# Split the layer-0 query head norm and rotary embedding into two half-width passes, with renumbered head-norm stages shared by ScalarE and VectorE

A Trainium2 kernel in raw Bass, reviewed for correctness before it was run.

## The reference

~~~python
import jax, jax.numpy as jnp
from jax import lax
import numpy as np
D_MODEL = 1024
BATCH = 1
SEQ = 256
DEPTH = 2
HEAD_DIM = 64
ROPE_THETA = 10000.0
NORM_EPS = 1e-6
GMLP_GROUPS = 4
GMLP_WIDTH = GMLP_GROUPS * HEAD_DIM
GMLP_CHUNK = 128
DIL_CONFIGS = ((128, 1), (512, 4), (2048, 16))
DIL_HEADS_PER_GROUP = 4
DIL_HEADS = DIL_HEADS_PER_GROUP * len(DIL_CONFIGS)
DIL_WIDTH = DIL_HEADS * HEAD_DIM
DIL_OUT_WIDTH = DIL_HEADS_PER_GROUP * HEAD_DIM
EVEN_IN = 2 * GMLP_WIDTH + 3 * DIL_WIDTH
EVEN_OUT = GMLP_WIDTH + DIL_OUT_WIDTH
MOBA_HEADS = 12
MOBA_WIDTH = MOBA_HEADS * HEAD_DIM
MOBA_BLOCK = 256
MOBA_TOPK = 3
MOBA_Q_CHUNK = 16
CONV_WIDTH = 256
CONV_TAPS = 3
ODD_IN = 3 * MOBA_WIDTH + 3 * CONV_WIDTH
ODD_OUT = MOBA_WIDTH + CONV_WIDTH
D_FF = 2816
N_EXPERTS = 8
TOP_K = 2
D_FF_EXPERT = 3584
N_EVEN = (DEPTH + 1) // 2
N_ODD = DEPTH // 2
kernel_name = "hybrid_gmlp_dilated_moba_shortconv_moe"
def rms_norm(x, g):
    xf = x.astype(jnp.float32)
    y = xf * lax.rsqrt(jnp.mean(xf * xf, axis=-1, keepdims=True) + NORM_EPS)
    return (y * g.astype(jnp.float32)).astype(x.dtype)
def rope_tables(seq):
    inv = 1.0 / (ROPE_THETA ** (jnp.arange(0, HEAD_DIM, 2, dtype=jnp.float32) / HEAD_DIM))
    ang = jnp.arange(seq, dtype=jnp.float32)[:, None] * inv[None, :]
    ang = jnp.concatenate([ang, ang], axis=-1)
    return jnp.cos(ang)[:, None, :], jnp.sin(ang)[:, None, :]
def apply_rope(x, cos, sin):
    xf = x.astype(jnp.float32)
    half = HEAD_DIM // 2
    rot = jnp.concatenate([-xf[..., half:], xf[..., :half]], axis=-1)
    return (xf * cos + rot * sin).astype(x.dtype)
def prep_qk(q, k, gq, gk, cos, sin):
    return apply_rope(rms_norm(q, gq), cos, sin), apply_rope(rms_norm(k, gk), cos, sin)
def swiglu(h, wg, wu, wd):
    return (jax.nn.silu(h @ wg) * (h @ wu)) @ wd
def gmlp_spatial_gating(z, v_gain, ws, bs):
    b, s, _ = z.shape
    z = jax.nn.gelu(z)
    u, v = z[..., :GMLP_WIDTH], z[..., GMLP_WIDTH:]
    v = rms_norm(v.reshape(b, s, GMLP_GROUPS, HEAD_DIM), v_gain.reshape(GMLP_GROUPS, HEAD_DIM))
    v = v.reshape(b, s // GMLP_CHUNK, GMLP_CHUNK, GMLP_GROUPS, HEAD_DIM)
    causal = jnp.tril(jnp.ones((GMLP_CHUNK, GMLP_CHUNK), dtype=bool))
    w = jnp.where(causal[None], ws, jnp.zeros_like(ws))
    y = jnp.einsum('gij,bcjgd->bcigd', w, v) + jnp.swapaxes(bs, 0, 1)[:, :, None]
    return u * y.reshape(b, s, GMLP_WIDTH)
def banded_causal_attention(q, k, v, band):
    n, L, h, dh = q.shape
    nb = -(-L // band)
    pad = nb * band - L
    def blocks(t):
        return jnp.pad(t, ((0, 0), (0, pad), (0, 0), (0, 0))).reshape(n, nb, band, h, dh)
    def with_prev(t):
        prev = jnp.pad(t[:, :-1], ((0, 0), (1, 0), (0, 0), (0, 0), (0, 0)))
        return jnp.concatenate([prev, t], axis=2)
    qb, kw, vw = blocks(q), with_prev(blocks(k)), with_prev(blocks(v))
    sc = jnp.einsum('nbqhd,nbkhd->nbhqk', qb, kw, preferred_element_type=jnp.float32) * (HEAD_DIM ** -0.5)
    qi = jnp.arange(band)[:, None] + band
    kj = jnp.arange(2 * band)[None, :]
    dist = qi - kj
    blk = jnp.arange(nb)[:, None, None]
    mask = (dist >= 0) & (dist <= band) & (blk * band - band + kj >= 0)
    sc = jnp.where(mask[None, :, None], sc, -jnp.inf)
    m = jnp.max(sc, axis=-1, keepdims=True)
    p = jnp.exp(sc - m)
    l = jnp.sum(p, axis=-1, keepdims=True)
    o = jnp.einsum('nbhqk,nbkhd->nbhqd', p, vw.astype(jnp.float32)) / l
    lse = (m + jnp.log(l))[..., 0]
    o = o.transpose(0, 1, 3, 2, 4).reshape(n, nb * band, h, dh)[:, :L]
    lse = lse.transpose(0, 1, 3, 2).reshape(n, nb * band, h)[:, :L]
    return o, lse
def to_strided(t, dil):
    b, s, h, dh = t.shape
    return t.reshape(b, s // dil, dil, h, dh).transpose(0, 2, 1, 3, 4).reshape(b * dil, s // dil, h, dh)
def from_strided(t, b, dil):
    rest = t.shape[2:]
    L = t.shape[1]
    t = t.reshape((b, dil, L) + rest)
    t = jnp.moveaxis(t, 1, 2)
    return t.reshape((b, L * dil) + rest)
def dilated_attention(q, k, v):
    b = q.shape[0]
    outs, lses = [], []
    for g, (window, dil) in enumerate(DIL_CONFIGS):
        hs = slice(g * DIL_HEADS_PER_GROUP, (g + 1) * DIL_HEADS_PER_GROUP)
        o, lse = banded_causal_attention(to_strided(q[:, :, hs], dil), to_strided(k[:, :, hs], dil),
                                         to_strided(v[:, :, hs], dil), window // dil)
        outs.append(from_strided(o, b, dil))
        lses.append(from_strided(lse, b, dil))
    w = jax.nn.softmax(jnp.stack(lses, axis=0), axis=0)
    return jnp.sum(w[..., None] * jnp.stack(outs, axis=0), axis=0)
def moba_attention(q, k, v):
    b, s, h, dh = q.shape
    q, k, v = (t.transpose(0, 2, 1, 3) for t in (q, k, v))
    nblk = -(-s // MOBA_BLOCK)
    pad = nblk * MOBA_BLOCK - s
    kb = jnp.pad(k, ((0, 0), (0, 0), (0, pad), (0, 0))).reshape(b, h, nblk, MOBA_BLOCK, dh)
    vb = jnp.pad(v, ((0, 0), (0, 0), (0, pad), (0, 0))).reshape(b, h, nblk, MOBA_BLOCK, dh)
    kmean = jnp.mean(kb.astype(jnp.float32), axis=3)
    pos = jnp.arange(s)
    own = pos // MOBA_BLOCK
    gate = jnp.einsum('bhsd,bhnd->bhsn', q.astype(jnp.float32), kmean)
    fully_past = jnp.arange(nblk)[None, :] < own[:, None]
    gate = jnp.where(fully_past, gate, -jnp.inf)
    top_val, top_idx = lax.top_k(gate, min(MOBA_TOPK, nblk))
    idx = jnp.concatenate([top_idx.astype(jnp.int32),
                           jnp.broadcast_to(own[None, None, :, None], (b, h, s, 1)).astype(jnp.int32)], axis=-1)
    valid = jnp.concatenate([jnp.isfinite(top_val), jnp.ones((b, h, s, 1), dtype=bool)], axis=-1)
    nc = s // MOBA_Q_CHUNK
    def chunks(t):
        return jnp.moveaxis(t.reshape((b, h, nc, MOBA_Q_CHUNK) + t.shape[3:]), 2, 0)
    bi = jnp.arange(b)[:, None, None, None]
    hi = jnp.arange(h)[None, :, None, None]
    offs = jnp.arange(MOBA_BLOCK)
    def attend(args):
        qc, ic, vc, pc = args
        kg = kb[bi, hi, ic]
        vg = vb[bi, hi, ic]
        sc = jnp.einsum('bhqd,bhqjnd->bhqjn', qc, kg, preferred_element_type=jnp.float32) * (HEAD_DIM ** -0.5)
        kpos = ic[..., None] * MOBA_BLOCK + offs
        mask = vc[..., None] & (kpos <= pc[None, None, :, None, None])
        sc = jnp.where(mask, sc, -jnp.inf)
        shp = sc.shape
        p = jax.nn.softmax(sc.reshape(shp[:3] + (-1,)), axis=-1).reshape(shp)
        return jnp.einsum('bhqjn,bhqjnd->bhqd', p, vg.astype(jnp.float32))
    out = lax.map(attend, (chunks(q), chunks(idx), chunks(valid), pos.reshape(nc, MOBA_Q_CHUNK)))
    out = jnp.moveaxis(out, 0, 2).reshape(b, h, s, dh)
    return out.transpose(0, 2, 1, 3)
def short_conv_mixer(bg, cg, xz, w):
    z = cg * xz
    s = z.shape[1]
    zp = jnp.pad(z, ((0, 0), (CONV_TAPS - 1, 0), (0, 0)))
    y = sum(w[t] * zp[:, t:t + s] for t in range(CONV_TAPS))
    return bg * y
def moe_swiglu(h, router_w, wg, wu, wd):
    logits = jnp.einsum('bsd,de->bse', h, router_w, preferred_element_type=jnp.float32)
    top_val, top_idx = lax.top_k(logits, TOP_K)
    gates = jax.nn.softmax(top_val, axis=-1)
    gate = jnp.einsum('bske,bsk->bse', jax.nn.one_hot(top_idx, N_EXPERTS, dtype=jnp.float32), gates).astype(h.dtype)
    out = jnp.zeros_like(h)
    for e in range(N_EXPERTS):
        out = out + gate[..., e:e + 1] * swiglu(h, wg[e], wu[e], wd[e])
    return out
def setup_inputs(seed: int = 0) -> dict:
    key = jax.random.key(seed)
    ks = jax.random.split(key, 22)
    def nrm(k, shape, scale):
        return jax.random.normal(k, shape, jnp.float32) * scale
    def gain(k, shape):
        return 1.0 + 0.02 * jax.random.normal(k, shape, jnp.float32)
    ne, no = N_EVEN, N_ODD
    return {
        'x': nrm(ks[0], (BATCH, SEQ, D_MODEL), 1.0),
        'norm_mix': gain(ks[1], (DEPTH, D_MODEL)),
        'norm_ffn': gain(ks[2], (DEPTH, D_MODEL)),
        'w_in_ab': nrm(ks[3], (ne, D_MODEL, EVEN_IN), D_MODEL ** -0.5),
        'gmlp_v_gain': gain(ks[4], (ne, GMLP_WIDTH)),
        'gmlp_ws': nrm(ks[5], (ne, GMLP_GROUPS, GMLP_CHUNK, GMLP_CHUNK), GMLP_CHUNK ** -0.5),
        'gmlp_bs': 1.0 + 0.1 * jax.random.normal(ks[6], (ne, GMLP_GROUPS, GMLP_CHUNK), jnp.float32),
        'dil_q_gain': gain(ks[7], (ne, HEAD_DIM)),
        'dil_k_gain': gain(ks[8], (ne, HEAD_DIM)),
        'w_out_ab': nrm(ks[9], (ne, EVEN_OUT, D_MODEL), EVEN_OUT ** -0.5),
        'ffn_w_gate': nrm(ks[10], (ne, D_MODEL, D_FF), D_MODEL ** -0.5),
        'ffn_w_up': nrm(ks[11], (ne, D_MODEL, D_FF), D_MODEL ** -0.5),
        'ffn_w_down': nrm(ks[12], (ne, D_FF, D_MODEL), D_FF ** -0.5),
        'w_in_cd': nrm(ks[13], (no, D_MODEL, ODD_IN), D_MODEL ** -0.5),
        'moba_q_gain': gain(ks[14], (no, HEAD_DIM)),
        'moba_k_gain': gain(ks[15], (no, HEAD_DIM)),
        'conv_w': nrm(ks[16], (no, CONV_TAPS, CONV_WIDTH), CONV_TAPS ** -0.5),
        'w_out_cd': nrm(ks[17], (no, ODD_OUT, D_MODEL), ODD_OUT ** -0.5),
        'router_w': nrm(ks[18], (no, D_MODEL, N_EXPERTS), D_MODEL ** -0.5),
        'moe_w_gate': nrm(ks[19], (no, N_EXPERTS, D_MODEL, D_FF_EXPERT), D_MODEL ** -0.5),
        'moe_w_up': nrm(ks[20], (no, N_EXPERTS, D_MODEL, D_FF_EXPERT), D_MODEL ** -0.5),
        'moe_w_down': nrm(ks[21], (no, N_EXPERTS, D_FF_EXPERT, D_MODEL), D_FF_EXPERT ** -0.5),
    }
def reference(x, norm_mix, norm_ffn, w_in_ab, gmlp_v_gain, gmlp_ws, gmlp_bs, dil_q_gain, dil_k_gain,
              w_out_ab, ffn_w_gate, ffn_w_up, ffn_w_down, w_in_cd, moba_q_gain, moba_k_gain, conv_w,
              w_out_cd, router_w, moe_w_gate, moe_w_up, moe_w_down):
    b, s, _ = x.shape
    cos, sin = rope_tables(s)
    for layer in range(DEPTH):
        i = layer // 2
        h = rms_norm(x, norm_mix[layer])
        if layer % 2 == 0:
            p = h @ w_in_ab[i]
            o1 = 2 * GMLP_WIDTH
            o2 = o1 + DIL_WIDTH
            o3 = o2 + DIL_WIDTH
            a_out = gmlp_spatial_gating(p[..., :o1], gmlp_v_gain[i], gmlp_ws[i], gmlp_bs[i])
            q = p[..., o1:o2].reshape(b, s, DIL_HEADS, HEAD_DIM)
            k = p[..., o2:o3].reshape(b, s, DIL_HEADS, HEAD_DIM)
            v = p[..., o3:].reshape(b, s, DIL_HEADS, HEAD_DIM)
            q, k = prep_qk(q, k, dil_q_gain[i], dil_k_gain[i], cos, sin)
            b_out = dilated_attention(q, k, v).reshape(b, s, DIL_OUT_WIDTH).astype(h.dtype)
            x = x + jnp.concatenate([a_out, b_out], axis=-1) @ w_out_ab[i]
            x = x + swiglu(rms_norm(x, norm_ffn[layer]), ffn_w_gate[i], ffn_w_up[i], ffn_w_down[i])
        else:
            p = h @ w_in_cd[i]
            o1 = MOBA_WIDTH
            o2 = 2 * MOBA_WIDTH
            o3 = 3 * MOBA_WIDTH
            o4 = o3 + CONV_WIDTH
            o5 = o4 + CONV_WIDTH
            q = p[..., :o1].reshape(b, s, MOBA_HEADS, HEAD_DIM)
            k = p[..., o1:o2].reshape(b, s, MOBA_HEADS, HEAD_DIM)
            v = p[..., o2:o3].reshape(b, s, MOBA_HEADS, HEAD_DIM)
            q, k = prep_qk(q, k, moba_q_gain[i], moba_k_gain[i], cos, sin)
            c_out = moba_attention(q, k, v).reshape(b, s, MOBA_WIDTH).astype(h.dtype)
            d_out = short_conv_mixer(p[..., o3:o4], p[..., o4:o5], p[..., o5:], conv_w[i])
            x = x + jnp.concatenate([c_out, d_out], axis=-1) @ w_out_cd[i]
            x = x + moe_swiglu(rms_norm(x, norm_ffn[layer]), router_w[i], moe_w_gate[i], moe_w_up[i], moe_w_down[i])
    return x
_drawn_inputs = setup_inputs
def setup_inputs(seed=0):
    import zlib
    import numpy as np
    out = dict(_drawn_inputs(seed))
    spreads = {}
    factors = {'gmlp_v_gain': 3.596,
     'dil_q_gain': 3.278,
     'dil_k_gain': 4.932,
     'moba_q_gain': 8.0,
     'moba_k_gain': 8.0}
    for name, (base, spread) in spreads.items():
        noise = np.random.default_rng([zlib.crc32(name.encode()), seed]).standard_normal(out[name].shape)
        drawn = base * np.exp(spread * noise) if base else spread * noise
        out[name] = __import__('jax').numpy.asarray(drawn.astype(out[name].dtype))
    for name, factor in factors.items():
        out[name] = (out[name] * factor).astype(out[name].dtype)
    return out
~~~

## The kernel before

This version passed the check below.

Parts that the change does not touch are left out, as marked.

~~~python
from contextlib import ExitStack
import numpy as np
import concourse.bass as bass
from concourse import mybir
F32 = mybir.dt.float32
F32R = mybir.dt.float32r
BF16 = mybir.dt.bfloat16
I32 = mybir.dt.int32
ACT = mybir.ActivationFunctionType
ALU = mybir.AluOpType
AX = mybir.AxisListType
P = 128
SEQ, D = 256, 1024
TT = SEQ // P
KD = D // P
HD = 64
HH = HD // 2
GW = 256
GG = 4
HEADS = 12
QW = HEADS * HD
CW = 256
FF = 2816
FE = 3584
NE = 8
EPS = 1e-6
QSCALE = HD ** -0.5
NEG = -1e30
RING = 7
TILE = 4096
UNIT = 1024
SPLITS = 4
AHEAD = 2
SLAB = 512
PHASE, FFN_PHASE = 32, -64
SHIFT_COLS = SEQ + 8
SLABS = FE // SLAB
JOB_TILES = 3 * SLABS
JOB_UNITS = JOB_TILES * TILE // UNIT
JOBS_MAX = NE + 3
JCOLS = JOBS_MAX + 1
C_ID, C_IOTA, C_UP, C_ONE = 0, 128, 256, 384
C_COS, C_SIN, C_LT = 512, 640, 768
C_TOK = C_LT + 64
C_SPARE = C_TOK + 2
C_QUAD = C_SPARE + 1
C_COLS = C_QUAD + 1
QUADS, QROWS = 4, 32
QD = D // QUADS
EMPTY = 1024
M_DIL0, M_DIL1, M_CAUSAL = 0, 384, 1152
M_COLS = M_CAUSAL + 256
R_MIX, R_FFN, R_BS, R_CONV = 0, 16, 32, 36
R_ROWS = R_CONV + 6
B_DQ, B_DK, B_MQ, B_MK, B_GV = 0, 64, 128, 192, 256
# ... lines 56 to 85 left out
def weight_stream(w_in_ab, w_out_ab, ffn_g, ffn_u, ffn_d, w_in_cd, w_out_cd):
# ... lines 87 to 125 left out
    first["moe"] = len(units)
    return tiles, units, first, widths
def decoder_trunk(nc, x, norm_mix, norm_ffn, w_in_ab, gmlp_v_gain, gmlp_ws, gmlp_bs, dil_q_gain, dil_k_gain,
                  w_out_ab, ffn_w_gate, ffn_w_up, ffn_w_down, w_in_cd, moba_q_gain, moba_k_gain, conv_w,
# ... lines 130 to 132 left out
    U_MOE, T_MOE = len(units), len(tiles)
# ... lines 134 to 137 left out
    with ExitStack() as ctx:
        base = (nc.sbuf_base + 31) // 32 * 32
        place = [base]
        def at(name, shape, dt, offset):
            return nc.alloc_sbuf_tensor_at(name, [P, *shape], dt, offset=offset)
        def keep(name, shape, dt=F32):
            size = int(np.prod(shape)) * (2 if dt == BF16 else 4)
            t = at(name, shape, dt, place[0])
            place[0] += (size + 31) // 32 * 32
            return t
        raw = keep("raw_ring", [RING, TILE])
        wh = keep("w_hi", [SPLITS, UNIT], F32R)
# ... lines 150 to 179 left out
        uv = at("p_uv", [TT, 2 * GW], F32, R1 + 18432)
        tmp = at("rope_tmp", [2, QW // 2], F32, R1 + 22528)
        squares = at("head_squares", [TT, QW // 2], F32, R1 + 18432)
        A_SLOT = (first["out_ab_tile"] - 2) % RING
        qT = at("qT", [6, SEQ], F32, base + A_SLOT * TILE * 4)
        kT = at("kT", [6, SEQ], F32, base + A_SLOT * TILE * 4 + 6144)
        cat_ab = at("cat_ab", [TT, 512], F32, R0 + 12288)
        probs = [at(f"probs{n}", [384], F32, R1 + 1536 * n) for n in range(4)]
# ... lines 188 to 190 left out
        C_SLOT = (T_MOE - 1) % RING
        c_qT = at("c_qT", [6, SEQ], F32, base + C_SLOT * TILE * 4)
        c_kT = at("c_kT", [6, SEQ], F32, base + C_SLOT * TILE * 4 + 6144)
        c_probs = [at("c_probs0", [512], F32, R1), at("c_probs1", [512], F32, R1 + 2048),
                   at("c_probs2", [512], F32, base + C_SLOT * TILE * 4 + 12288),
                   at("c_probs3", [512], F32, base + C_SLOT * TILE * 4 + 14336)]
        c_probs_t = at("c_probs_T", [2, 512], F32, R1 + 4096)
        c_rope = at("c_rope", [2, QW // 2], F32, R1 + 18432)
# ... lines 199 to 231 left out
        x_rows = nc.dram_tensor("x_quarter_rows", (SEQ * QUADS, QD), F32, kind="Internal").ap()
        slots = nc.dram_tensor("slot_table", (P * JCOLS, 2), F32, kind="Internal").ap()
        sums = nc.dram_tensor("row_sums", (SEQ + P, D), F32, kind="Internal").ap()
        ps = ctx.enter_context(nc.psum_tensor("psum", [P, 8, 512], F32))
        ident = cst[:, C_ID:C_ID + P]
        def sem(name):
            return ctx.enter_context(nc.semaphore(name))
# ... lines 239 to 257 left out
        xt_done, xt_hi, xt_lo = sem("xt_done"), sem("xt_hi"), sem("xt_lo")
        proj_act = sem("proj_act")
        sq_ready, sq_used = sem("squares_ready"), sem("squares_used")
        head_ms, head_std, head_rstd = sem("head_ms"), sem("head_std"), sem("head_rstd")
        q_roped, k_roped = sem("q_roped"), sem("k_roped")
        k0_roped, k1_roped = sem("k0_roped"), sem("k1_roped")
        gv_ms, gv_std, gv_rstd, gv_ready = sem("gv_ms"), sem("gv_std"), sem("gv_rstd"), sem("gv_ready")
# ... lines 265 to 298 left out
        SS, MS, SD, RS = 0, 2, 4, 6
        HSS, HMS, HSD, HRS, HN = 16, 72, 128, 184, 56
        MX, NM, LS, RL = 240, 264, 288, 312
        def head_sums(at_, which, t):
            c = at_ + 8 + (which * TT + t) * HEADS
            return small[:, c:c + HEADS]
        T_SEL, T_RANK, T_GATE, T_LG, T_MX, T_DIFF, T_EXP, T_G1, T_G2, T_DEN = 0, 16, 32, 48, 64, 80, 82, 84, 86, 88
        T_TMP, T_POS, T_OVER, T_OIDX, T_W, T_Q, T_JP = 96, 112, 136, 144, 152, 176, 192
        T_STOK, T_SGATE, T_F, T_CMP, T_CMP2 = 208, 220, 240, 256, 384
        T_PAIR, T_ROW, T_GSLOT, T_SROW = 448, 456, 516, 517
        T_QUADS, T_SLOTS = T_CMP, T_CMP2
        T_WASTE = T_QUADS + QUADS * 2 * JCOLS
        def bank(b, cols=512):
            return ps[:, b, 0:cols]
        def raw_unit(u):
            t, r0, n, c0, w = units[u]
            _, nrow, ncol = tiles[t]
            full = raw[:, t % RING, 0:nrow * ncol].rearrange("p (k f) -> p k f", f=ncol)
            return full[:, r0:r0 + n, c0:c0 + w]
        def part(buf, u, w):
            return buf[:, u % SPLITS, :].rearrange("p (k f) -> p k f", f=w)
        def split_hi(act, u):
            if u >= U_MOE:
                return
            t, _, _, _, w = units[u]
            if u < 3:
# ... lines 325 to 330 left out
        def split_lo(dve, u):
            if u >= U_MOE:
                return
            w = units[u][4]
            dve.wait_ge(hi_ready, u + 1)
            dve.tensor_tensor(part(wl, u, w), raw_unit(u), part(wh, u, w).bitcast(F32),
                              ALU.subtract).then_inc(lo_ready, 1)
        def moe_raw(i, q):
            return raw[:, i % RING, q * UNIT:(q + 1) * UNIT]
        def moe_split_hi(act, j, v):
            i, q = divmod(v, TILE // UNIT)
# ... lines 342 to 345 left out
            act.activation(wh[:, v % SPLITS, :], moe_raw(i, q), ACT.Copy).then_inc(hi_ready, 1)
        def moe_split_lo(dve, j, v):
            i, q = divmod(v, TILE // UNIT)
            dve.wait_ge(hi_ready, j * JOB_UNITS + (U_MOE + v + 1))
            dve.tensor_tensor(wl[:, v % SPLITS, :], moe_raw(i, q), wh[:, v % SPLITS, :].bitcast(F32),
                              ALU.subtract).then_inc(lo_ready, 1)
        job_steps = [("g", 0), ("u", 0), ("g", 1), ("u", 1)]
        for i in range(2, SLABS):
            job_steps += [("g", i), ("u", i), ("d", i - 2)]
        job_steps += [("d", SLABS - 2), ("d", SLABS - 1)]
        TURNS = (SLABS + 1) // 2
        heads_of = [(n // 4, [g * 4 + n % 4 for g in range(3)]) for n in range(8)]
        C_ITEMS = ([(0, h, 3) for h in (0, 1, 6, 7)] + [(1, h, 2) for h in (0, 1, 4, 5, 8, 9)])
        C_N = len(C_ITEMS)
        C_PAIRS = C_N // 2
        C_FILL = ((2, 2), (1, 1), (1, 1), (1, 1), (1, 1))
        CONV_BANK, C_O_BANK = (0, 1, 1), (2, 3, 2, 3, 4)
        C_O0 = 8
        U_V4 = first["conv"] - 2
        def c_keys(n):
            return P * (C_ITEMS[n][0] + 1)
        def c_scores(n, seg):
            keys = c_keys(n)
            return ps[:, 4 + n % 2, seg * keys:(seg + 1) * keys]
        def q_rstd(n):
            tt, h0, ns = C_ITEMS[n]
            return head_sums(HRS, 0, tt)[:, h0:h0 + 2 * ns - 1:2]
        def c_rope_part(eng, link, scratch, which, t, h0, n, roped, rooted=True):
            w = n * HD
            c0 = which * QW + h0 * HD
            v = pqk[:, t, c0:c0 + w].rearrange("p (h d) -> p h d", d=HD)
            t1 = scratch[:, 0, 0:w].rearrange("p (h d) -> p h d", d=HD)
            t2 = scratch[:, 1, 0:w].rearrange("p (h d) -> p h d", d=HD)
            cos = rope_t[:, 2 * which, t, :]
            sin = rope_t[:, 2 * which + 1, t, :]
            eng.tensor_tensor(t1, v, cos.unsqueeze(1).broadcast_to([P, n, HD]), ALU.mult)
            for a, b in ((0, HH), (HH, 0)):
                ins = eng.tensor_tensor(t2[:, :, a:a + HH], v[:, :, b:b + HH],
                                        sin[:, a:a + HH].unsqueeze(1).broadcast_to([P, n, HH]), ALU.mult)
            link(ins)
            if not rooted:
                ins = eng.tensor_tensor(v, t1, t2, ALU.add)
            else:
                link(eng.tensor_tensor(t1, t1, t2, ALU.add))
                rs = head_sums(HRS, which, t)[:, h0:h0 + n]
                ins = eng.tensor_tensor(v, t1, rs.unsqueeze(2).broadcast_to([P, n, HD]), ALU.mult)
            if roped is None:
                link(ins)
            else:
                ins.then_inc(roped, 1)
        score_banks = [(0,), (1,), (2,), (3,), (0, 1), (2, 3), (0, 1), (2, 3)]
        P_ACT = (2, 3, 5)
        P_DVE = (0, 1, 4, 6, 7)
        O_PAIRS = 4
        def scores_psum(n):
            b, keys = score_banks[n], P * len(score_banks[n])
            flat = ps[:, b[0]:b[0] + len(b), :].rearrange("p b f -> p (b f)")
            return flat[:, 0:4 * keys].rearrange("p (s k) -> p s k", k=keys)[:, 0:3, :]
        col_tiles = ((0, 1, 2, "g", 3, 4), (0, 1, 2, 3, 4))
        read_act = ((1, 2, 3, 4, 5, 6), (7, 8, 9, 10, 11))
        squares_after = ({1: ((0, 0), (0, 1)), 2: ((1, 0), (1, 1))}, {0: ((0, 0),), 1: ((0, 1),), 2: ((1, 0), (1, 1))})
        heads_order = ((0, 0), (0, 1), (0, 2), (1, 0), (1, 1), (1, 2))
        heads_banks = (4, 5, 6, 7, 0, 1)
        U_GV, U_V3, U_V4L = 12, 16, 20
        QK_AB = 5
        QUARTER_BANKS = (5, 3, 4, 1)
# ... lines 412 to 414 left out
        U_IN, U_FFN = first["in_cd"], first["ffn"]
        PAIR_BANKS = (1, 3, 6, 7)
# ... lines 417 to 422 left out
        def _(sp):
# ... lines 424 to 426 left out
            EARLY = 5
# ... lines 428 to 452 left out
            for t, (src, nrow, ncol) in enumerate(tiles):
# ... lines 454 to 469 left out
                if t == 1:
                    for src, at_, n in ((dil_q_gain, B_DQ, HD), (dil_k_gain, B_DK, HD), (moba_q_gain, B_MQ, HD),
                                        (moba_k_gain, B_MK, HD), (gmlp_v_gain, B_GV, GW)):
                        sp.dma_start(row_src[0:1, at_:at_ + n], src).then_inc(rows_loaded, 16)
                    sp.dma_start(cst[:, P:C_COLS], const_f32[:, P:C_COLS]).then_inc(const_loaded, 16)
                    sp.dma_start(ws_in[:, :, :], gmlp_ws[0].rearrange("g i j -> i g j")).then_inc(ws_loaded, 16)
# ... lines 476 to 499 left out
        def _(pool):
            pool.wait_ge(ws_loaded, 16)
            pool.affine_select(out=ws_in[:, :, :], in_=ws_in[:, :, :], compare_op=ALU.is_ge, fill=0.0, base=0,
                               pattern=[[0, GG], [-1, P]], channel_multiplier=1).then_inc(ws_masked, 1)
            pool.dma_start(msk[:, :], const_mask).then_inc(masks_loaded, 16)
# ... lines 505 to 529 left out
            for t in range(TT):
                rs = small[:, HRS + t * GG:HRS + (t + 1) * GG]
                step(pool.tensor_tensor(v[:, t], v[:, t], rs.unsqueeze(2).broadcast_to([P, GG, HD]), ALU.mult))
            pool.tensor_tensor(uv[:, :, GW:2 * GW], uv[:, :, GW:2 * GW],
                               rowpar[:, B_GV:B_GV + GW].unsqueeze(1).broadcast_to([P, TT, GW]),
                               ALU.mult).then_inc(gv_ready, 1)
            pool.wait_ge(q_roped, 1)
            pool.wait_ge(k_roped, 1)
            rope_tables(B_MQ, B_MK)
# ... lines 539 to 640 left out
        def _(pe):
# ... lines 642 to 702 left out
            def project(u0, u1, layer, c0=0):
                u, c = u0, c0
                while u < u1:
# ... lines 706 to 714 left out
                    if c >= 2:
                        pe.wait_ge(proj_act, read_act[layer][c - 2])
                    while u < u1 and units[u][0] == t:
                        _, r0, n, _, w = units[u]
# ... lines 719 to 730 left out
            def heads_T(i0, i1):
                for i in range(i0, i1):
                    which, b0 = heads_order[i]
                    if i == 0:
                        pe.wait_ge(q_roped, 1)
                        pe.wait_ge(row_ready, 1)
                        pe.wait_ge(wsT_ready, 1)
                    if i == 3:
                        pe.wait_ge(k_roped, 1)
                    if i == 4:
                        pe.wait_ge(proj_act, 5)
                    for bb in range(2):
                        for t in range(TT):
# ... lines 744 to 757 left out
            def attention():
# ... lines 759 to 801 left out
                scores_pair(0)
                pe.wait_ge(proj_act, 6)
                pe.wait_ge(v_last, 1)
                scores_pair(1)
# ... lines 806 to 831 left out
            def c_heads_q():
                pe.wait_ge(q_roped, 2)
                pe.wait_ge(row_scale_ready, 2)
                for i in range(3):
# ... lines 836 to 841 left out
            def c_heads_k(t):
                if t == 0:
                    pe.wait_ge(k0_roped, 1)
                else:
                    pe.wait_ge(k1_roped, 1)
                    pe.wait_ge(proj_act, 10)
                for b, blks in zip(k_banks[t], (range(0, 4), range(4, 6))):
                    if b == 6:
# ... lines 850 to 881 left out
            def c_output_pair(p):
                tt, _, ns = C_ITEMS[2 * p]
                pe.wait_ge(pT_ready, C_O0 + 2 * p + 2)
                if p == 0:
                    pe.wait_ge(proj_act, 11)
                    pe.wait_ge(qkT_act, QK_AB + 7)
                if p in (2, 3):
# ... lines 889 to 898 left out
            def conv_half(n):
# ... lines 900 to 902 left out
                if half == 0:
                    pe.wait_ge(lo_ready, u + 1)
                    if i == 0:
                        pe.wait_ge(proj_act, 11)
                    if i == 4:
                        pe.wait_ge(cv_z, 1)
# ... lines 909 to 1052 left out
            def down(b, u, tts):
                s, c = downs[b]
                for tt in tts:
                    for half in range(2):
                        cs = slice(half * 512, half * 512 + 512)
                        sl = slice(tt * P, tt * P + P)
                        mm = three(bank(4 + 2 * tt + half), fh_hi[:, s % 2, c, sl],
                                   fh_lo[:, s % 2, c, sl], wh[:, u % SPLITS, cs],
                                   wl[:, u % SPLITS, cs], b == 0, b == nblk - 1)
                return mm
            def shift_phase(b):
                flat = ffn_hi[:, 0:2, :].rearrange("p k f -> p (k f)")
                pe.matmul(bank(b, SHIFT_COLS), ffn_hi[:, 0, 0:P], flat[:, 0:SHIFT_COLS], start=True, stop=True)
            def ffn():
# ... lines 1067 to 1080 left out
                for s in range(1, len(widths)):
                    for bb in range(widths[s] // P):
                        b = block_first[s] + bb
                        j = b - 4
                        for which in range(2):
                            if j < 2:
                                pe.wait_ge((silu0_ready, h0_ready)[which], j + 1)
                            else:
                                pe.wait_ge((gate_scaled, fh_ready)[which], j - 1)
                            pe.wait_ge(lo_ready, u + 1)
                            if s >= 2 and bb == 0 and which == 0:
                                shift_phase(b % 2)
                            for k in range(KD):
                                mm = three(ps[:, 2 * which + b % 2, 0:SEQ], part(wh, u, P)[:, k, :], part(wl, u, P)[:, k, :],
                                           ffn_hi[:, k, :], ffn_lo[:, k, :], k == 0, k == KD - 1)
                            mm.then_inc(unit_used, 1)
# ... lines 1097 to 1220 left out
        def _(act):
# ... lines 1222 to 1237 left out
            def row_root(n):
                act.wait_ge(ms_ready, n + 1)
                act.activation(small[:, SD:SD + 2], small[:, MS:MS + 2], ACT.Sqrt).then_inc(std_ready, 1)
            def copy_scale(n):
                act.wait_ge(row_scale_done, n)
                act.activation(row_scale[:, 0, :], ps[:, 6, 0:SEQ], ACT.Copy).then_inc(row_scale_ready, 1)
            def begin_x():
                act.preload_act_table(ACT.Sqrt)
                act.wait_ge(col_ready, 1)
                x_hi(0, 0, 0)
# ... lines 1248 to 1257 left out
            def begin_ffn():
# ... lines 1259 to 1266 left out
                x_hi(1, 1, 1)
                act.preload_act_table(ACT.Sqrt)
                row_square(1, 0)
                split_hi(act, U_FFN + 4)
# ... lines 1271 to 1276 left out
            def begin_cd():
                split_hi(act, U_IN)
                x_hi(2, 0, 0)
                split_hi(act, U_IN + 1)
                x_hi(2, 0, 1)
                split_hi(act, U_IN + 2)
                split_hi(act, U_IN + 3)
                x_hi(2, 1, 0)
                x_hi(2, 1, 1)
                act.preload_act_table(ACT.Sqrt)
                row_square(2, 0)
                split_hi(act, U_IN + 4)
                row_square(2, 1)
                split_hi(act, U_IN + 5)
                row_root(2)
                split_hi(act, U_IN + 6)
                split_hi(act, U_IN + 7)
            def evict(u_end, c, m, ncol, layer):
                b = (c % 2) * 2
                act.wait_ge(unit_used, u_end)
                dst = pqk[:, :, m * 512:m * 512 + ncol] if m < 3 else pv[:, :, (m - 3) * 512:(m - 3) * 512 + ncol]
                for tt in range(TT):
                    ins = act.activation(dst[:, tt, :], ps[:, b + tt, 0:ncol], ACT.Copy, scale=small[:, RS + tt:RS + tt + 1])
                ins.then_inc(proj_act, 1)
            def square(dst, which, r):
                at_ = which * QW + r * 6 * HD
                act.activation(dst[:, :, :], pqk[:, :, at_:at_ + 6 * HD], ACT.Square).then_inc(sq_ready, 1)
            def roots(which):
                act.wait_ge(head_ms, which + 1)
                c = 8 + which * TT * HEADS
                act.activation(small[:, HSD + c:HSD + c + TT * HEADS], small[:, HMS + c:HMS + c + TT * HEADS],
                               ACT.Sqrt).then_inc(head_std, 1)
            def project_ab():
                for u in range(4):
                    split_hi(act, u + SPLITS)
                act.wait_ge(rstd_ready, 1)
                evict(4, 0, 0, 512, 0)
                for u in range(4, 8):
                    split_hi(act, u + SPLITS)
                evict(8, 1, 1, 512, 0)
                act.wait_ge(proj_act, 2)
                square(squares, 0, 0)
                square(tmp, 0, 1)
                act.wait_ge(setup_pe, 4)
                act.activation(ws_t[:, :, :], ps[:, 5, :].rearrange("p (g f) -> p g f", g=GG), ACT.Copy).then_inc(wsT_ready, 1)
                split_hi(act, U_GV)
                roots(0)
                for u in range(U_GV + 1, U_V3):
                    split_hi(act, u)
                evict(12, 2, 2, 512, 0)
                act.wait_ge(proj_act, 3)
                act.wait_ge(sq_used, 1)
                square(squares, 1, 0)
                split_hi(act, U_V3)
                act.wait_ge(sq_used, 2)
                act.wait_ge(q_roped, 1)
                square(tmp, 1, 1)
                split_hi(act, U_V3 + 1)
                split_hi(act, U_V3 + 2)
                roots(1)
                act.preload_act_table(ACT.Gelu_apprx_tanh)
                act.wait_ge(unit_used, U_V3)
                act.wait_ge(sq_used, 4)
                act.activation(uv[:, 0, :], bank(2), ACT.Gelu_apprx_tanh, scale=small[:, RS:RS + 1])
                act.activation(uv[:, 1, :], bank(3), ACT.Gelu_apprx_tanh, scale=small[:, RS + 1:RS + 2]).then_inc(proj_act, 1)
                act.preload_act_table(ACT.Sqrt)
                for u in range(U_V3 + 3, first["out_ab"] + 1):
                    split_hi(act, u)
                evict(U_V4L, 4, 3, 512, 0)
                split_hi(act, first["out_ab"] + 1)
                act.wait_ge(lo_ready, U_V4L)
                for i in range(3):
                    turned_heads(i)
                split_hi(act, first["out_ab"] + 2)
                turned_heads(3)
                act.wait_ge(gv_ms, 1)
                act.activation(small[:, HSD:HSD + 8], small[:, HMS:HMS + 8], ACT.Sqrt).then_inc(gv_std, 1)
                turned_heads(4)
                act.preload_act_table(ACT.Exp)
                act.wait_ge(unit_used, first["out_ab"])
                act.activation(pv[:, 0, 512:QW], ps[:, 2, 0:QW - 512], ACT.Copy, scale=small[:, RS:RS + 1]).then_inc(proj_act, 1)
                split_hi(act, first["out_ab"] + 3)
            def turned_heads(i):
                which, b0 = heads_order[i]
                act.wait_ge(qkT_done, i + 1)
                act.activation((qT, kT)[which][:, 2 * b0:2 * b0 + 2, :],
                               ps[:, heads_banks[i], :].rearrange("p (b f) -> p b f", b=2), ACT.Copy).then_inc(qkT_act, 1)
            def project_cd(u0, u1):
                u, c = u0, 0
                while u < u1:
# ... lines 1367 to 1377 left out
                    evict(u, c, m, ncol, 1)
                    for which, r in squares_after[1].get(m, ()):
                        act.wait_ge(proj_act, read_act[1][c])
                        n = 4 + 2 * which + r
                        act.wait_ge(sq_used, n)
                        if n == 4:
                            act.wait_ge(q_roped, 1)
                            act.wait_ge(k_roped, 1)
                        square(tmp, which, r)
                    if m == 2:
                        act.wait_ge(head_ms, 3)
                        act.activation(small[:, HSD + 8:HSD + HN], small[:, HMS + 8:HMS + HN],
                                       ACT.Sqrt).then_inc(head_std, 1)
                        act.preload_act_table(ACT.Exp)
                    c += 1
# ... lines 1393 to 1468 left out
            def c_attention():
# ... lines 1470 to 1473 left out
                for tt in range(TT):
                    ins = act.activation(pv[:, tt, 512:QW], ps[:, tt, 0:QW - 512], ACT.Copy, scale=small[:, RS + tt:RS + tt + 1])
                ins.then_inc(proj_act, 1)
                split_hi(act, U_V4 + 1 + SPLITS)
                c_exp(0)
# ... lines 1479 to 1545 left out
            def root(t):
                act.wait_ge(last_ms, t + 1)
                act.activation(small[:, SD + t:SD + t + 1], small[:, MS + t:MS + t + 1], ACT.Sqrt).then_inc(last_std, 1)
            def square(t):
                act.wait_ge(res_added, 8 + 2 * t + 2)
                act.activation(xs[:, t, :], xres[:, t, :], ACT.Square,
                               accum_out=small[:, SS + t:SS + t + 1]).then_inc(square_done, 1)
            def scaled(t):
                act.wait_ge(last_rstd, t + 1)
                act.wait_ge(square_done, t + 1)
                act.activation(xs[:, t, :], xres[:, t, :], ACT.Copy, scale=small[:, RS + t:RS + t + 1]).then_inc(xs_rows_ready, 1)
            act.preload_act_table(ACT.Sqrt)
            square(0)
            moe_split_hi(act, 0, 0)
            root(0)
# ... lines 1561 to 1563 left out
            for half in range(2):
                act.wait_ge(xt_done, 15 + half)
                act.activation(raw_t[:, 4 * half:4 * half + 4, P:2 * P], ps[:, 6 + half, :].rearrange("p (k f) -> p k f", k=4),
                               ACT.Copy).then_inc(raw_ready_act, 1)
            square(1)
            root(1)
            scaled(1)
# ... lines 1571 to 1637 left out
        def _(dve):
# ... lines 1639 to 1654 left out
            def row_mean(n):
                dve.wait_ge(sq_act, 2 * n + 2)
                dve.tensor_scalar(small[:, MS:MS + 2], small[:, SS:SS + 2], 1.0 / D, EPS, ALU.mult,
                                  ALU.add).then_inc(ms_ready, 1)
            def row_inverse(n):
                dve.wait_ge(std_ready, n + 1)
                dve.reciprocal(small[:, RS:RS + 2], small[:, SD:SD + 2]).then_inc(rstd_ready, 1)
            def diagonal(n):
                dve.wait_ge(rstd_ready, n + 1)
# ... lines 1664 to 1698 left out
            def begin_cd():
                residual(1, 0)
                split_lo(dve, U_IN)
                x_lo(2, 0, 0)
                split_lo(dve, U_IN + 1)
                x_lo(2, 0, 1)
                residual(1, 1)
                split_lo(dve, U_IN + 2)
                split_lo(dve, U_IN + 3)
                x_lo(2, 1, 0)
                x_lo(2, 1, 1)
                split_lo(dve, U_IN + 4)
                row_mean(2)
                split_lo(dve, U_IN + 5)
                row_inverse(2)
                diagonal(2)
                split_lo(dve, U_IN + 6)
                split_lo(dve, U_IN + 7)
            def group_sums(src, heads, dst):
                sq = tmp[:, 0, 0:heads * HD]
                link(dve.tensor_tensor(sq, src, src, ALU.mult))
                link(dve.tensor_reduce(dst, sq.rearrange("p (h d) -> p h d", d=HD), AX.X, ALU.add))
            def head_squares(layer, which, r, src):
                dve.wait_ge(sq_ready, 4 * layer + 2 * which + r + 1)
                at_ = HSS + 8 + which * TT * HEADS
                sums = small[:, at_:at_ + TT * HEADS].rearrange("p (t h) -> p t h", t=TT)
                dve.tensor_reduce(sums[:, :, 6 * r:6 * r + 6], src[:, :, :].rearrange("p t (h d) -> p t h d", d=HD),
                                  AX.X, ALU.add).then_inc(sq_used, 1)
            def head_rstds(n, c, width):
                dve.wait_ge(sq_used, (2, 4, 8)[n])
                dve.tensor_scalar(small[:, HMS + c:HMS + c + width], small[:, HSS + c:HSS + c + width], 1.0 / HD, EPS,
                                  ALU.mult, ALU.add).then_inc(head_ms, 1)
                dve.wait_ge(head_std, n + 1)
                dve.reciprocal(small[:, HRS + c:HRS + c + width], small[:, HSD + c:HSD + c + width]).then_inc(head_rstd, 1)
                dve.wait_ge(head_rstd, n + 1)
            def project_ab():
                for u in range(4):
                    split_lo(dve, u + SPLITS)
                dve.wait_ge(setup_pe, 2)
                dve.tensor_copy(colpar[:, 16:R_ROWS], ps[:, 6, 16:R_ROWS]).then_inc(col_ready, 1)
                dve.wait_ge(setup_pe, 3)
                for c_ in (B_DQ, B_MQ):
                    dve.tensor_scalar(rowpar[:, c_:c_ + HD], ps[:, 4, c_:c_ + HD], QSCALE, None, ALU.mult)
                dve.tensor_copy(rowpar[:, B_DK:B_DK + HD], ps[:, 4, B_DK:B_DK + HD])
                dve.tensor_copy(rowpar[:, B_MK:512], ps[:, 4, B_MK:512]).then_inc(row_ready, 1)
                for u in range(4, 8):
                    split_lo(dve, u + SPLITS)
                head_squares(0, 0, 0, squares)
                head_squares(0, 0, 1, tmp)
                head_rstds(0, 8, TT * HEADS)
                dve.wait_ge(rope_ready, 1)
                for n in range(4):
                    split_lo(dve, U_GV + n)
                    c_rope_part(dve, link, tmp, 0, n // 2, 6 * (n % 2), 6, q_roped if n == 3 else None)
                split_lo(dve, U_V3)
                head_squares(0, 1, 0, squares)
                head_squares(0, 1, 1, tmp)
                head_rstds(1, 8 + TT * HEADS, TT * HEADS)
                for n in range(4):
                    split_lo(dve, U_V3 + 1 + n)
                    c_rope_part(dve, link, tmp, 1, n // 2, 6 * (n % 2), 6, k_roped if n == 3 else None)
                dve.wait_ge(k_roped, 1)
                split_lo(dve, U_V3 + 5)
                dve.wait_ge(proj_act, 4)
                for t_ in range(TT):
                    group_sums(uv[:, t_, GW:2 * GW], GG, small[:, HSS + t_ * GG:HSS + (t_ + 1) * GG])
                dve.tensor_scalar(small[:, HMS:HMS + 8], small[:, HSS:HSS + 8], 1.0 / HD, EPS,
                                  ALU.mult, ALU.add).then_inc(gv_ms, 1)
                which, b0 = heads_order[5]
                dve.wait_ge(qkT_done, 6)
                dve.tensor_copy((qT, kT)[which][:, 2 * b0:2 * b0 + 2, :],
                                ps[:, heads_banks[5], :].rearrange("p (b f) -> p b f", b=2)).then_inc(qkT_dve, 1)
                dve.wait_ge(gv_std, 1)
                dve.reciprocal(small[:, HRS:HRS + 8], small[:, HSD:HSD + 8]).then_inc(gv_rstd, 1)
                dve.wait_ge(unit_used, first["out_ab"])
                dve.tensor_scalar(pv[:, 1, 512:QW], ps[:, 3, 0:QW - 512], small[:, RS + 1:RS + 2], None, ALU.mult).then_inc(v_last, 1)
            def c_project():
                u = first["in_cd"]
                head_squares(1, 0, 0, tmp)
                dve.wait_ge(rope_ready, 2)
                dve.wait_ge(proj_act, 7)
                u += 4
                for w in range(4):
                    split_lo(dve, u + w + SPLITS)
                    if w < TT:
                        c_rope_part(dve, link, c_rope, 0, w, 0, 6, None, False)
                head_squares(1, 0, 1, tmp)
                dve.wait_ge(proj_act, 8)
                u += 4
                for w in range(4):
                    split_lo(dve, u + w + SPLITS)
                    if w < TT:
                        c_rope_part(dve, link, c_rope, 0, w, 6, 6, q_roped if w == TT - 1 else None, False)
                        dve.wait_ge(q_roped, w + 1)
                for r in range(2):
                    head_squares(1, 1, r, tmp)
                head_rstds(2, 8, 2 * TT * HEADS)
                dve.wait_ge(row_scale_ready, 2)
                dve.tensor_tensor(row_scale[:, 1, :], row_scale[:, 0, :], row_scale[:, 0, :], ALU.mult).then_inc(row_square_ready, 1)
                dve.wait_ge(proj_act, 9)
                u += 4
                for w in range(4):
                    t, h0 = divmod(w, 2)
                    c_rope_part(dve, link, c_rope, 1, t, 6 * h0, 6, (None, k0_roped, None, k1_roped)[w])
                    if w == 1:
                        dve.wait_ge(k0_roped, 1)
                    if w == 0:
                        split_lo(dve, u + SPLITS)
                        split_lo(dve, u + 1 + SPLITS)
                    if w == 2:
                        split_lo(dve, u + w + SPLITS)
            def attention():
                def maximum(n):
                    keys = P * (heads_of[n][0] + 1)
                    dve.wait_ge(s_done, n + 1)
                    if n >= 6:
                        dve.wait_ge(pT_done, 2 * (n - 6) + 2)
                    m0 = (M_DIL0, M_DIL1)[heads_of[n][0]]
                    link(dve.tensor_tensor_reduce(
                        probs[n][:, 0:3 * keys].rearrange("p (s k) -> p s k", s=3), scores_psum(n),
                        msk[:, m0:m0 + 3 * keys].rearrange("p (s k) -> p s k", s=3), 1.0, NEG, ALU.add, ALU.max,
                        small[:, MX + 3 * n:MX + 3 * n + 1]))
                    dve.tensor_scalar(small[:, NM + 3 * n:NM + 3 * n + 1], small[:, MX + 3 * n:MX + 3 * n + 1],
                                      -1.0, None, ALU.mult).then_inc(max_ready, 1)
                def inverse(n0, n1):
                    c = slice(3 * n0, 3 * n1 - 2, 3)
                    dve.wait_ge(p_ready, n1)
                    dve.reciprocal(small[:, RL:RL + 24][:, c], small[:, LS:LS + 24][:, c]).then_inc(p_recip, 1)
                def scale(n, recips):
                    keys = 3 * P * (heads_of[n][0] + 1)
# ... lines 1829 to 1881 left out
            def c_scale(n):
# ... lines 1883 to 1886 left out
                if n < 4:
                    dve.reciprocal(small[:, RL + c:RL + c + ns], small[:, LS + c:LS + c + ns]).then_inc(c_recip, 1)
                    return
                link(dve.reciprocal(small[:, RL + c:RL + c + ns], small[:, LS + c:LS + c + ns]))
                v = c_probs[n % 4][:, 0:ns * keys].rearrange("p (s k) -> p s k", s=ns)
                dve.tensor_tensor(v, v, small[:, RL + c:RL + c + ns].unsqueeze(2).broadcast_to([P, ns, keys]),
# ... lines 1893 to 2032 left out
            def mean_square(t):
                dve.wait_ge(square_done, t + 1)
                dve.tensor_scalar(small[:, MS + t:MS + t + 1], small[:, SS + t:SS + t + 1], 1.0 / D, EPS, ALU.mult,
                                  ALU.add).then_inc(last_ms, 1)
            def root_of(t):
                dve.wait_ge(last_std, t + 1)
                dve.reciprocal(small[:, RS + t:RS + t + 1], small[:, SD + t:SD + t + 1]).then_inc(last_rstd, 1)
            last_residual(0)
            mean_square(0)
# ... lines 2042 to 2236 left out
_INS = ["x", "norm_mix", "norm_ffn", "w_in_ab", "gmlp_v_gain", "gmlp_ws", "gmlp_bs", "dil_q_gain", "dil_k_gain",
        "w_out_ab", "ffn_w_gate", "ffn_w_up", "ffn_w_down", "w_in_cd", "moba_q_gain", "moba_k_gain", "conv_w",
        "w_out_cd", "router_w", "moe_w_gate", "moe_w_up", "moe_w_down"]
def kernel(**inputs):
# ... lines 2241 to 2244 left out
    for name in _INS:
        a = np.ascontiguousarray(inputs[name])
        arrays[f"in_{name}"] = a
        args.append(nc.dram_tensor(f"in_{name}", a.shape, mybir.dt.from_np(a.dtype), kind="ExternalInput").ap())
    for name, a in zip(("const_f32", "const_mask"), constant_tables()):
        arrays[name] = a
        args.append(nc.dram_tensor(name, a.shape, mybir.dt.from_np(a.dtype), kind="ExternalInput").ap())
    args.append(nc.dram_tensor("out", (1, SEQ, D), F32, kind="ExternalOutput").ap())
# ... lines 2253 to 2256 left out
~~~

## The change

The change starts the layer-0 query normalisation as soon as the first projection chunk is evicted, instead of waiting for two chunks. Query heads 0 to 5 are squared, rooted and rotated while the second chunk is still being projected, and heads 6 to 11 follow. A helper `rstd_heads(base, n)` gives each stage its slice of the statistics columns, so `roots` and `head_rstds` take only a stage number. The key stage of layer 0 becomes stage 2 and the joint stage of layer 1 becomes stage 3.

~~~diff
--- before.py
+++ after.py
@@ -369,8 +369,16 @@
             return ps[:, 4 + n % 2, seg * keys:(seg + 1) * keys]
         def q_rstd(n):
             tt, h0, ns = C_ITEMS[n]
             return head_sums(HRS, 0, tt)[:, h0:h0 + 2 * ns - 1:2]
+        def rstd_heads(base, n):
+            if n == 3:
+                return small[:, base + 8:base + 8 + 2 * TT * HEADS]
+            at_ = base + 8 + (n == 2) * TT * HEADS
+            heads = small[:, at_:at_ + TT * HEADS]
+            if n == 2:
+                return heads
+            return heads.rearrange("p (t h) -> p t h", t=TT)[:, :, 6 * n:6 * n + 6]
         def c_rope_part(eng, link, scratch, which, t, h0, n, roped, rooted=True):
             w = n * HD
             c0 = which * QW + h0 * HD
             v = pqk[:, t, c0:c0 + w].rearrange("p (h d) -> p h d", d=HD)
@@ -1300,41 +1308,41 @@
                 ins.then_inc(proj_act, 1)
             def square(dst, which, r):
                 at_ = which * QW + r * 6 * HD
                 act.activation(dst[:, :, :], pqk[:, :, at_:at_ + 6 * HD], ACT.Square).then_inc(sq_ready, 1)
-            def roots(which):
-                act.wait_ge(head_ms, which + 1)
-                c = 8 + which * TT * HEADS
-                act.activation(small[:, HSD + c:HSD + c + TT * HEADS], small[:, HMS + c:HMS + c + TT * HEADS],
-                               ACT.Sqrt).then_inc(head_std, 1)
+            def roots(n):
+                act.wait_ge(head_ms, n + 1)
+                act.activation(rstd_heads(HSD, n), rstd_heads(HMS, n), ACT.Sqrt).then_inc(head_std, 1)
             def project_ab():
                 for u in range(4):
                     split_hi(act, u + SPLITS)
                 act.wait_ge(rstd_ready, 1)
                 evict(4, 0, 0, 512, 0)
+                act.wait_ge(proj_act, 1)
+                square(squares, 0, 0)
+                roots(0)
                 for u in range(4, 8):
                     split_hi(act, u + SPLITS)
                 evict(8, 1, 1, 512, 0)
                 act.wait_ge(proj_act, 2)
-                square(squares, 0, 0)
-                square(tmp, 0, 1)
+                act.wait_ge(sq_used, 1)
+                square(squares, 0, 1)
                 act.wait_ge(setup_pe, 4)
                 act.activation(ws_t[:, :, :], ps[:, 5, :].rearrange("p (g f) -> p g f", g=GG), ACT.Copy).then_inc(wsT_ready, 1)
                 split_hi(act, U_GV)
-                roots(0)
+                roots(1)
                 for u in range(U_GV + 1, U_V3):
                     split_hi(act, u)
                 evict(12, 2, 2, 512, 0)
                 act.wait_ge(proj_act, 3)
-                act.wait_ge(sq_used, 1)
+                act.wait_ge(sq_used, 2)
                 square(squares, 1, 0)
                 split_hi(act, U_V3)
-                act.wait_ge(sq_used, 2)
                 act.wait_ge(q_roped, 1)
                 square(tmp, 1, 1)
                 split_hi(act, U_V3 + 1)
                 split_hi(act, U_V3 + 2)
-                roots(1)
+                roots(2)
                 act.preload_act_table(ACT.Gelu_apprx_tanh)
                 act.wait_ge(unit_used, U_V3)
                 act.wait_ge(sq_used, 4)
                 act.activation(uv[:, 0, :], bank(2), ACT.Gelu_apprx_tanh, scale=small[:, RS:RS + 1])
@@ -1723,14 +1731,13 @@
                 at_ = HSS + 8 + which * TT * HEADS
                 sums = small[:, at_:at_ + TT * HEADS].rearrange("p (t h) -> p t h", t=TT)
                 dve.tensor_reduce(sums[:, :, 6 * r:6 * r + 6], src[:, :, :].rearrange("p t (h d) -> p t h d", d=HD),
                                   AX.X, ALU.add).then_inc(sq_used, 1)
-            def head_rstds(n, c, width):
-                dve.wait_ge(sq_used, (2, 4, 8)[n])
-                dve.tensor_scalar(small[:, HMS + c:HMS + c + width], small[:, HSS + c:HSS + c + width], 1.0 / HD, EPS,
-                                  ALU.mult, ALU.add).then_inc(head_ms, 1)
+            def head_rstds(n):
+                dve.wait_ge(sq_used, (1, 2, 4, 8)[n])
+                dve.tensor_scalar(rstd_heads(HMS, n), rstd_heads(HSS, n), 1.0 / HD, EPS, ALU.mult, ALU.add).then_inc(head_ms, 1)
                 dve.wait_ge(head_std, n + 1)
-                dve.reciprocal(small[:, HRS + c:HRS + c + width], small[:, HSD + c:HSD + c + width]).then_inc(head_rstd, 1)
+                dve.reciprocal(rstd_heads(HRS, n), rstd_heads(HSD, n)).then_inc(head_rstd, 1)
                 dve.wait_ge(head_rstd, n + 1)
             def project_ab():
                 for u in range(4):
                     split_lo(dve, u + SPLITS)
@@ -1740,21 +1747,27 @@
                 for c_ in (B_DQ, B_MQ):
                     dve.tensor_scalar(rowpar[:, c_:c_ + HD], ps[:, 4, c_:c_ + HD], QSCALE, None, ALU.mult)
                 dve.tensor_copy(rowpar[:, B_DK:B_DK + HD], ps[:, 4, B_DK:B_DK + HD])
                 dve.tensor_copy(rowpar[:, B_MK:512], ps[:, 4, B_MK:512]).then_inc(row_ready, 1)
-                for u in range(4, 8):
-                    split_lo(dve, u + SPLITS)
                 head_squares(0, 0, 0, squares)
-                head_squares(0, 0, 1, tmp)
-                head_rstds(0, 8, TT * HEADS)
+                head_rstds(0)
                 dve.wait_ge(rope_ready, 1)
-                for n in range(4):
-                    split_lo(dve, U_GV + n)
-                    c_rope_part(dve, link, tmp, 0, n // 2, 6 * (n % 2), 6, q_roped if n == 3 else None)
+                for t_ in range(TT):
+                    c_rope_part(dve, link, tmp, 0, t_, 0, 6, None)
+                    split_lo(dve, 4 + t_ + SPLITS)
+                split_lo(dve, 6 + SPLITS)
+                split_lo(dve, 7 + SPLITS)
+                head_squares(0, 0, 1, squares)
+                head_rstds(1)
+                for t_ in range(TT):
+                    split_lo(dve, U_GV + t_)
+                    c_rope_part(dve, link, tmp, 0, t_, 6, 6, q_roped if t_ == TT - 1 else None)
+                split_lo(dve, U_GV + 2)
+                split_lo(dve, U_GV + 3)
                 split_lo(dve, U_V3)
                 head_squares(0, 1, 0, squares)
                 head_squares(0, 1, 1, tmp)
-                head_rstds(1, 8 + TT * HEADS, TT * HEADS)
+                head_rstds(2)
                 for n in range(4):
                     split_lo(dve, U_V3 + 1 + n)
                     c_rope_part(dve, link, tmp, 1, n // 2, 6 * (n % 2), 6, k_roped if n == 3 else None)
                 dve.wait_ge(k_roped, 1)
@@ -1791,9 +1804,9 @@
                         c_rope_part(dve, link, c_rope, 0, w, 6, 6, q_roped if w == TT - 1 else None, False)
                         dve.wait_ge(q_roped, w + 1)
                 for r in range(2):
                     head_squares(1, 1, r, tmp)
-                head_rstds(2, 8, 2 * TT * HEADS)
+                head_rstds(3)
                 dve.wait_ge(row_scale_ready, 2)
                 dve.tensor_tensor(row_scale[:, 1, :], row_scale[:, 0, :], row_scale[:, 0, :], ALU.mult).then_inc(row_square_ready, 1)
                 dve.wait_ge(proj_act, 9)
                 u += 4
~~~

## The check

The check is the build for the chip, then a run in the instruction-level simulator with its race detector on. The run must end, and the outputs must be finite and agree with the reference within bounds. The ways it can end:

A. it passes
B. a data race: two accesses to the same memory (SBUF, PSUM or DRAM) that nothing orders, a PSUM bank conflict among them
C. a semaphore race: a wait that different increments can meet, or an increment or clear that is not ordered with a wait and can change what the wait sees
D. deadlock or hang: instructions wait on each other for ever, whether the build finds the cycle, the simulator stops, or the run times out
E. NaN or inf turns up in an output or on the way
F. wrong values: finite, but they differ from the reference by more than the check allows
G. a read of memory that was never written or still holds another tile's data, or an access out of bounds
H. the build refuses the kernel: no space, an operand or instruction that the hardware rules do not allow, or a check of the builder such as low-precision accumulation
I. the chip stops the program with an error

## The review, before the run

**Semaphore counts (highest risk).** The change adds one stage to the `head_ms` / `head_std` / `head_rstd` chain.

- On VectorE, layer 0 now runs `head_rstds(0)`, `(1)` and `(2)`, so `head_ms` reaches 3 before layer 1. Layer 1 runs `head_rstds(3)`, which raises it to 4 and then waits for `head_std` >= 4.
- On ScalarE, `roots(0..2)` wait for 1, 2 and 3, which matches.
- The layer-1 root does not go through `roots`. It is written out in `project_cd` under `if m == 2:` as `act.wait_ge(head_ms, 3)`, and no hunk touches it. Before the change, 3 was the layer-1 increment. Now 3 is the layer-0 key increment, so this wait is already met.

The remaining question is whether something else orders that root.

- Just before it, ScalarE runs `square(tmp, 1, 1)` after `act.wait_ge(sq_used, 7)`, which raises `sq_ready` to 8.
- VectorE needs that 8 for its last `head_squares(1, 1, 1, tmp)`. It then waits for `sq_used` 8 and writes `rstd_heads(HMS, 3)`, columns 80 to 127.
- The ScalarE Sqrt reads `small[:, HMS + 8:HMS + HN]`, the same 48 columns, with no wait on that write.
- VectorE waits only on the square, not on the Sqrt, before it writes. Neither direction is ordered.

In time, the Sqrt would run beside the 768-element reduce and read layer-0 mean squares. Its `head_std` increment is the fourth, so `dve.wait_ge(head_std, n + 1)` with n = 3 passes and the reciprocal consumes stale roots. Undetected, that gives finite wrong q and k scales under gains of about 8.

With the detector on, the first symptom should be the unordered `HMS` read and write. The increments themselves come from one engine in order, so this is not a semaphore race. It does not hang, because the early wait is met and the `head_std` total is still 4.

**`squares`.** ScalarE writes it for (0,0) and VectorE reduces it to `sq_used` 1. The second write waits `act.wait_ge(sq_used, 1)`, and the third (key) write waits for 2. The gelu into the aliasing `uv` waits for 4. Safe.

**`tmp`.** It now serves only as rotary scratch until `square(tmp, 1, 1)`, which waits `q_roped` 1. Safe. Any earlier tenants of this region and of `squares` sit in omitted lines, and both are now written sooner.

**`pqk`.** Heads 0 to 5 are columns 0 to 383, inside chunk 0, and `act.wait_ge(proj_act, 1)` covers them. Heads 6 to 11 are columns 384 to 767 and wait for `proj_act` 2. VectorE rotates columns 0 to 383 in place while `evict(8, 1, 1, ...)` writes 512 to 1023, which is disjoint. The in-place rotation follows the square through `sq_ready`.

**Layer-0 progress.**

- ScalarE now blocks in `roots(0)` before splitting units 8 to 11. VectorE needs only `hi_ready` 8, `setup_pe` 3 and `sq_ready` 1 to answer. The old order already required `setup_pe` 3 before `lo_ready` 9, so PE can supply it.
- VectorE waits `rope_ready` earlier. Pool's table follows `row_ready`, which is raised before that point, though some Pool lines are not shown.
- `split_lo` still visits units 8 to 16 in ascending order, so `lo_ready` counts match. `q_roped` does not depend on `split_hi(U_V3)`. No cycle found.

**Shapes and indices.** Stages 0 and 1 are `[P, 2, 6]` views of 24 columns. Stage 2 is offset by 24 and stage 3 spans 48. HSS 24 to 71, HMS 80 to 127, HSD 136 to 183 and HRS 192 to 239 do not collide. The operands are plain strided fp32, and every column is written before it is read. The Trainium skill's VectorE page says the pipeline drain does not make a same-engine read-after-write safe; `head_rstd` and `link` provide those waits here.

**Least trusted place:** `act.wait_ge(head_ms, 3)` in `project_cd`, which needed 4.

Chances: A 3%, B 83%, C 2%, D 3%, E 1%, F 7%, G 0.5%, H 0.4%, I 0.1%.

Forecast: B

## The result

The version failed with a data race.

~~~text
RaceCondition: Single-core race (core 0)
WRITE(small_56) without proper synchronization with prior op READ(small_56) which is Activation instruction #265, but this WRITE is only synchronized with Activation instructions through #264.
Prior Instruction I-5942 : ACT Activation wait:S[head_ms]>=3 out=[dt.float32@small_56_set+136:[[352, 128], [1, 48]]] in=[dt.float32@small_56_set+80:[[352, 128], [1, 48]], 0, 1, 0] func=ActivationFunctionType.Sqrt  update:S[head_std]++1
Current Instruction I-7480 : DVE TensorScalarPtr wait:S[squares_used]>=8 out=[dt.float32@small_56_set+80:[[352, 128], [1, 48]]] in=[dt.float32@small_56_set+24:[[352, 128], [1, 48]], 0.015625, 0.000001] op0=AluOpType.mult reverse0=False op1=AluOpType.add reverse1=False apply_transpose=False is_tensor_scalar_addr=False is_scalar_tensor_tensor=False is_tensor_tensor_scan=False negate_second_output=False  update:S[head_ms]++1
~~~

## The repair

A later version passed the same check. Against the failing version:

~~~diff
--- before.py
+++ after.py
@@ -1387,19 +1387,19 @@
                     for which, r in squares_after[1].get(m, ()):
                         act.wait_ge(proj_act, read_act[1][c])
                         n = 4 + 2 * which + r
                         act.wait_ge(sq_used, n)
                         if n == 4:
                             act.wait_ge(q_roped, 1)
                             act.wait_ge(k_roped, 1)
                         square(tmp, which, r)
                     if m == 2:
-                        act.wait_ge(head_ms, 3)
+                        act.wait_ge(head_ms, 4)
                         act.activation(small[:, HSD + 8:HSD + HN], small[:, HMS + 8:HMS + HN],
                                        ACT.Sqrt).then_inc(head_std, 1)
                         act.preload_act_table(ACT.Exp)
                     c += 1
             def attention():
                 def exp(n):
                     keys = 3 * P * (heads_of[n][0] + 1)
                     act.wait_ge(max_ready, n + 1)
                     c = 3 * n
~~~

## Why

**The fault.** The change splits the layer-0 query stage in two, so every later stage on the `head_ms` / `head_std` chain moves up by one. One consumer was left behind. The layer-1 root in `project_cd` does not call `roots(n)`. It spells out its own wait and operands:

`act.wait_ge(head_ms, 3)`
`act.activation(small[:, HSD + 8:HSD + HN], small[:, HMS + 8:HMS + HN],`

**The counts.** Only `head_rstds` raises `head_ms` in the code shown, once per call.

- Before: layer 0 made two increments (queries, keys). Layer 1 made the third, and the wait for 3 meant exactly that one.
- After: layer 0 calls `head_rstds(0)`, `(1)` and `(2)`, which gives 3. Layer 1 calls `head_rstds(3)`, which gives 4. The wait for 3 is met in layer 0. ScalarE's own `roots(2)` had already waited for 3.

**The message.** In `project_cd` at `m == 2`, ScalarE issues `square(tmp, 1, 1)` and then the Sqrt. VectorE's last `head_squares(1, 1, r, tmp)` waits for `sq_ready` 8, which that square raises. The reduce then takes `sq_used` to 8, and the TensorScalar in `head_rstds(3)` follows.

VectorE therefore knows that ScalarE has finished the square and nothing later. That fits "only synchronized with Activation instructions through #264", one short of the Sqrt, #265. Matching #264 to this square is an inference from code order.

The operands match. The Sqrt reads `small` from 72 + 8 = 80, 48 columns, and writes from 136. The TensorScalar reads from 24 and writes from 80, 48 columns, with factor 0.015625 = 1/64. The tool prints the Sqrt still carrying `wait:S[head_ms]>=3`. The read came first and the write meant to feed it came second, so the detector reports an unordered write after a read.

**What would follow.** The Sqrt's increment is the fourth on `head_std`, so `dve.wait_ge(head_std, n + 1)` with n = 3 passes. The reciprocal would then use roots of old columns. From the lines shown these hold layer-0 mean squares. The run stopped before any output, so the numerical damage was not run.

**The repair.** Its only changed line is `act.wait_ge(head_ms, 4)`. The fourth increment sits on the conflicting TensorScalar itself, so the write completes before the Sqrt reads. This restores the intended data flow and does not merely quiet the detector. It adds no cycle: before the change ScalarE waited at this place for the same layer-1 increment, and that version passed. The later version passed the same check. No other line was changed, so the split passes, the reuse of `squares`, the earlier `rope_ready` wait and `rstd_heads` were not at fault.

**Not settled.** The evidence does not show which values the Sqrt actually read, or how far the output would have moved.

## On a chip

It would very likely do harm: the Sqrt has nothing to wait for after its square, while VectorE must first reduce 768 elements per partition, so layer 1 would get reciprocal roots from stale statistics, finite and wrong, with no error raised. This rests on the code and on the Trainium skill's architecture overview, which says the engines run in parallel and synchronise only through semaphores; no chip run is shown.

## The review in hindsight

The review was right, in both letter and place. The deciding step was to look for every wait on the renumbered semaphore rather than only those inside the edited hunks: "The layer-1 root does not go through `roots`. It is written out in `project_cd` under `if m == 2:` as `act.wait_ge(head_ms, 3)`, and no hunk touches it."

It then asked whether another semaphore happened to supply the order. It followed `sq_ready` 8 and `sq_used` 8 and found that they cover the square but not the Sqrt. It also gave the columns, 80 to 127, which the tool prints as offset 80 with 48 elements.

Two neighbouring letters were closed by argument. A hang was excluded because the early wait is already met and `head_std` still totals 4. A semaphore race was excluded because the increments come from one engine in order. The places it could not fully see, such as Pool's rope table and earlier tenants of `squares` and `tmp`, turned out harmless: the repaired version passed with those lines unchanged.

## What to carry to other kernels

When a change inserts or splits a stage that increments a counting semaphore, list every wait on that semaphore in the whole kernel and recompute its threshold, including waits written inline outside the helper that was renumbered. A threshold left too low need not hang: it can be met by an earlier stage, and its consumer can then run ahead of its producer. Then check whether some other semaphore orders the same pair; here the square's semaphore covered the instruction just before the Sqrt and not the Sqrt itself.
